# A change to a kernel

A Trainium2 kernel in raw Bass for eight cores. Each change is traced through the code before it is run; then its result is given, and at the end why.

## The reference

~~~python
import math
import jax, jax.numpy as jnp
from jax import lax
import numpy as np
D_MODEL = 1024
BATCH = 4
SEQ = 4096
DEPTH = 1
MLA_HEADS = 8
MLA_Q_RANK = 256
MLA_KV_RANK = 128
MLA_NOPE = 64
MLA_ROPE = 32
MLA_V = 64
SWA_Q_HEADS = 16
SWA_KV_HEADS = 2
SWA_HEAD = 64
WINDOW = 128
BLOCK = 128
REL_BUCKETS = 32
REL_MAX_DIST = 128
D_FF = 4 * D_MODEL
ROPE_THETA = 10000.0
EPS = 1e-6
IN_SIZES = (MLA_Q_RANK, MLA_KV_RANK, MLA_ROPE,
            SWA_Q_HEADS * SWA_HEAD, SWA_KV_HEADS * SWA_HEAD, SWA_KV_HEADS * SWA_HEAD,
            D_MODEL, D_MODEL)
D_IN = sum(IN_SIZES)
kernel_name = "hybrid_mla_swa_gated_adaln_block"
def rmsnorm(x, g):
    xf = x.astype(jnp.float32)
    y = xf * lax.rsqrt(jnp.mean(xf * xf, axis=-1, keepdims=True) + EPS)
    return (y * g.astype(jnp.float32)).astype(x.dtype)
def modulate(h, shift, scale):
    return h * (1 + scale[:, None, :]) + shift[:, None, :]
def apply_rope(t, pos):
    half = t.shape[-1] // 2
    inv = ROPE_THETA ** (-jnp.arange(half, dtype=jnp.float32) / half)
    ang = pos.astype(jnp.float32)[..., None] * inv
    cos = jnp.cos(ang)[:, :, None, :]
    sin = jnp.sin(ang)[:, :, None, :]
    t1 = t[..., :half].astype(jnp.float32)
    t2 = t[..., half:].astype(jnp.float32)
    return jnp.concatenate([t1 * cos - t2 * sin, t1 * sin + t2 * cos], axis=-1).astype(t.dtype)
def rel_bucket(rel):
    n = jnp.maximum(rel, 0)
    max_exact = REL_BUCKETS // 2
    nf = jnp.maximum(n, 1).astype(jnp.float32)
    large = max_exact + (jnp.log(nf / max_exact) / math.log(REL_MAX_DIST / max_exact)
                         * (REL_BUCKETS - max_exact)).astype(jnp.int32)
    large = jnp.minimum(large, REL_BUCKETS - 1)
    return jnp.where(n < max_exact, n, large)
def mla_attention(q_lat, kv_lat, k_rope_raw, pos, g_q, g_kv, w_uq, w_ukv):
    B, S, _ = q_lat.shape
    q = jnp.einsum('bsr,rhd->bshd', rmsnorm(q_lat, g_q), w_uq)
    q_nope = q[..., :MLA_NOPE]
    q_pe = apply_rope(q[..., MLA_NOPE:], pos)
    kv = jnp.einsum('bsr,rhd->bshd', rmsnorm(kv_lat, g_kv), w_ukv)
    k_nope = kv[..., :MLA_NOPE]
    v = kv[..., MLA_NOPE:]
    k_pe = apply_rope(k_rope_raw[:, :, None, :], pos)[:, :, 0, :]
    scale = (MLA_NOPE + MLA_ROPE) ** -0.5
    nblk = S // BLOCK
    qn = q_nope.reshape(B, nblk, BLOCK, MLA_HEADS, MLA_NOPE).transpose(1, 0, 2, 3, 4)
    qp = q_pe.reshape(B, nblk, BLOCK, MLA_HEADS, MLA_ROPE).transpose(1, 0, 2, 3, 4)
    k_idx = jnp.arange(S)
    def one_block(args):
        i, qn_i, qp_i = args
        s = (jnp.einsum('bqhd,bkhd->bhqk', qn_i, k_nope)
             + jnp.einsum('bqhd,bkd->bhqk', qp_i, k_pe)).astype(jnp.float32) * scale
        q_idx = i * BLOCK + jnp.arange(BLOCK)
        mask = k_idx[None, :] <= q_idx[:, None]
        s = jnp.where(mask[None, None], s, -jnp.inf)
        p = jax.nn.softmax(s, axis=-1).astype(v.dtype)
        return jnp.einsum('bhqk,bkhd->bqhd', p, v)
    out = lax.map(one_block, (jnp.arange(nblk), qn, qp))
    return out.transpose(1, 0, 2, 3, 4).reshape(B, S, MLA_HEADS * MLA_V)
def swa_attention(q, k, v, pos, sinks, rel_bias):
    B, S = q.shape[0], q.shape[1]
    nblk = S // BLOCK
    G = SWA_Q_HEADS // SWA_KV_HEADS
    qb = q.reshape(B, nblk, BLOCK, SWA_KV_HEADS, G, SWA_HEAD)
    def band(t):
        tb = t.reshape((B, nblk, BLOCK) + t.shape[2:])
        pad = [(0, 0), (1, 0)] + [(0, 0)] * (tb.ndim - 2)
        prev = jnp.pad(tb, pad)[:, :-1]
        return jnp.concatenate([prev, tb], axis=2)
    kb, vb = band(k), band(v)
    s = jnp.einsum('bnqhgd,bnkhd->bnhgqk', qb, kb).astype(jnp.float32) * (SWA_HEAD ** -0.5)
    pq = pos.reshape(B, nblk, BLOCK)
    pk = band(pos)
    bucket = rel_bucket(pq[..., :, None] - pk[..., None, :])
    bias = rel_bias[:, bucket]
    bias = bias.reshape((SWA_KV_HEADS, G) + bias.shape[1:]).transpose(2, 3, 0, 1, 4, 5)
    s = s + bias.astype(jnp.float32)
    a = jnp.arange(BLOCK)[:, None]
    b = jnp.arange(2 * BLOCK)[None, :]
    dist = BLOCK + a - b
    band_ok = (dist >= 0) & (dist < WINDOW)
    blk = jnp.arange(nblk)[:, None, None]
    k_ok = (blk * BLOCK - BLOCK + b[None]) >= 0
    mask = band_ok[None] & k_ok
    s = jnp.where(mask[None, :, None, None], s, -jnp.inf)
    sink = jnp.broadcast_to(
        sinks.reshape(SWA_KV_HEADS, G)[None, None, :, :, None, None].astype(jnp.float32),
        s.shape[:-1] + (1,))
    p = jax.nn.softmax(jnp.concatenate([s, sink], axis=-1), axis=-1)[..., :-1]
    out = jnp.einsum('bnhgqk,bnkhd->bnqhgd', p.astype(vb.dtype), vb)
    return out.reshape(B, S, SWA_Q_HEADS * SWA_HEAD)
def setup_inputs(seed: int = 0) -> dict:
    key = jax.random.key(seed)
    ks = jax.random.split(key, 24)
    f32 = jnp.float32
    nrm = lambda k, shape, s: jax.random.normal(k, shape, f32) * s
    x = jax.random.normal(ks[0], (BATCH, SEQ, D_MODEL), f32)
    c = jax.random.normal(ks[1], (BATCH, D_MODEL), f32)
    start = jax.random.randint(ks[2], (BATCH, 1), 0, 1024, dtype=jnp.int32)
    positions = start + jnp.arange(SEQ, dtype=jnp.int32)[None, :]
    return {
        "x": x,
        "c": c,
        "positions": positions,
        "rel_bias": nrm(ks[3], (SWA_Q_HEADS, REL_BUCKETS), 0.5),
        "ada_w": nrm(ks[4], (DEPTH, D_MODEL, 6 * D_MODEL), 0.5 * D_MODEL ** -0.5),
        "ada_b": nrm(ks[5], (DEPTH, 6 * D_MODEL), 0.02),
        "ln_mix_g": 1.0 + nrm(ks[6], (DEPTH, D_MODEL), 0.01),
        "w_in": nrm(ks[7], (DEPTH, D_MODEL, D_IN), D_MODEL ** -0.5),
        "b_gate": nrm(ks[8], (DEPTH, 2 * D_MODEL), 0.02),
        "mla_q_norm_g": 1.0 + nrm(ks[9], (DEPTH, MLA_Q_RANK), 0.01),
        "mla_kv_norm_g": 1.0 + nrm(ks[10], (DEPTH, MLA_KV_RANK), 0.01),
        "w_uq": nrm(ks[11], (DEPTH, MLA_Q_RANK, MLA_HEADS, MLA_NOPE + MLA_ROPE), MLA_Q_RANK ** -0.5),
        "w_ukv": nrm(ks[12], (DEPTH, MLA_KV_RANK, MLA_HEADS, MLA_NOPE + MLA_V), MLA_KV_RANK ** -0.5),
        "swa_sinks": nrm(ks[13], (DEPTH, SWA_Q_HEADS), 0.5),
        "w_o_mla": nrm(ks[14], (DEPTH, MLA_HEADS * MLA_V, D_MODEL), (MLA_HEADS * MLA_V) ** -0.5),
        "w_o_swa": nrm(ks[15], (DEPTH, SWA_Q_HEADS * SWA_HEAD, D_MODEL), (SWA_Q_HEADS * SWA_HEAD) ** -0.5),
        "w_o": nrm(ks[16], (DEPTH, D_MODEL, D_MODEL), D_MODEL ** -0.5),
        "ln_mlp_g": 1.0 + nrm(ks[17], (DEPTH, D_MODEL), 0.01),
        "w_ff1": nrm(ks[18], (DEPTH, D_MODEL, D_FF), D_MODEL ** -0.5),
        "w_ff2": nrm(ks[19], (DEPTH, D_FF, D_MODEL), D_FF ** -0.5),
        "ln_final_g": 1.0 + nrm(ks[20], (D_MODEL,), 0.01),
    }
def reference(x, c, positions, rel_bias, ada_w, ada_b, ln_mix_g, w_in, b_gate,
              mla_q_norm_g, mla_kv_norm_g, w_uq, w_ukv, swa_sinks, w_o_mla, w_o_swa, w_o,
              ln_mlp_g, w_ff1, w_ff2, ln_final_g):
    B, S, D = x.shape
    HQ, HKV = SWA_Q_HEADS, SWA_KV_HEADS
    bounds = []
    acc = 0
    for sz in IN_SIZES[:-1]:
        acc += sz
        bounds.append(acc)
    for l in range(DEPTH):
        mod = jax.nn.silu(c) @ ada_w[l] + ada_b[l]
        sh1, sc1, ga1, sh2, sc2, ga2 = jnp.split(mod, 6, axis=-1)
        h = modulate(rmsnorm(x, ln_mix_g[l]), sh1, sc1)
        proj = h @ w_in[l]
        q_lat, kv_lat, k_rope, q_s, k_s, v_s, gl_a, gl_b = jnp.split(proj, bounds, axis=-1)
        y_mla = mla_attention(q_lat, kv_lat, k_rope, positions,
                              mla_q_norm_g[l], mla_kv_norm_g[l], w_uq[l], w_ukv[l])
        y_swa = swa_attention(q_s.reshape(B, S, HQ, SWA_HEAD),
                              k_s.reshape(B, S, HKV, SWA_HEAD),
                              v_s.reshape(B, S, HKV, SWA_HEAD),
                              positions, swa_sinks[l], rel_bias)
        g_a = jax.nn.sigmoid(gl_a + b_gate[l, :D])
        g_b = jax.nn.sigmoid(gl_b + b_gate[l, D:])
        merged = g_a * (y_mla @ w_o_mla[l]) + g_b * (y_swa @ w_o_swa[l])
        x = x + ga1[:, None, :] * (merged @ w_o[l])
        h = modulate(rmsnorm(x, ln_mlp_g[l]), sh2, sc2)
        u = jnp.square(jax.nn.relu(h @ w_ff1[l]))
        x = x + ga2[:, None, :] * (u @ w_ff2[l])
    return rmsnorm(x, ln_final_g)
~~~

## The kernel

This version passes the check below. Parts that the changes do not touch are left out, as marked.

~~~python
import math
from contextlib import ExitStack
import numpy as np
import concourse.bass as bass
import concourse.mybir as mybir
from concourse.bass_utils import run_bass_kernel_spmd
F32 = mybir.dt.float32
BF16 = mybir.dt.bfloat16
I32 = mybir.dt.int32
AF = mybir.ActivationFunctionType
ALU = mybir.AluOpType
D = 1024
S_LEN = 4096
T = 2048
# ... lines 15 to 24 left out
class Sched:
# ... lines 26 to 197 left out
    def _filter(self, e, evs):
        best = {}
        for (key, val) in evs:
            if key[0] == "eng":
                src = key[1]
# ... lines 203 to 219 left out
    def op(self, e, fn, reads=(), writes=(), sig=True, cost=0.5):
        if self.cap is not None:
            self.cap.append((self.op, (e, fn), {"reads": reads, "writes": writes, "sig": sig}, e, tuple(reads),
                             tuple(writes), sig, cost, 0))
            return
        waits = self._deps(e, reads, writes)
        if not sig:
            self.pending[e][0].extend(reads)
            self.pending[e][1].extend(writes)
            self.prog[e].append((waits, fn, None))
            return
        if self.cnt[e] >= EPOCH:
            self.epoch[e] += 1
            self.cnt[e] = 0
        self.cnt[e] += 1
        key = ("eng", e, self.epoch[e])
        ev = (key, self.cnt[e])
        pr, pw = self.pending[e]
        self._commit(ev, list(reads) + pr, list(writes) + pw)
        self.pending[e] = ([], [])
        self.prog[e].append((waits, fn, (key, 1)))
    def dma(self, e, out, in_, semkey, reads=(), writes=(), group=False, **kw):
        if self.cap is not None:
            nb = out.size() * (2 if out.dtype == BF16 else 4)
            self.cap.append((self.dma, (e, out, in_, semkey), dict(kw, reads=reads, writes=writes, group=group), e,
                             tuple(reads), tuple(writes), True, 0.9 if e == "pool" else 0.05, nb))
            return
        key = ("dma", semkey)
        if group:
            waits = [w for w in self._deps(e, reads, writes) if w[0] != key]
        else:
            waits = self._deps(e, reads, writes)
            prev = self.dma_cnt.get(key, 0)
            if prev > 0 and self.seen[e].get(key, -1) < prev and all(w[0] != key for w in waits):
                waits.append((key, prev))
                self.seen[e][key] = prev
        self.dma_cnt[key] = self.dma_cnt.get(key, 0) + 16
        ev = (key, self.dma_cnt[key])
        if group:
            self.seen[e].pop(key, None)
        self._commit(ev, reads, writes)
        def fn(eng, out=out, in_=in_, kw=kw):
            return eng.dma_start(out=out, in_=in_, **kw)
        self.prog[e].append((waits, fn, (key, 16)))
# ... lines 264 to 309 left out
class Arena:
    def __init__(self, base, limit, plan=None):
        self.base = base
# ... lines 313 to 315 left out
    def alloc(self, nbytes, p0, p1, names=""):
        nbytes = (nbytes + 63) // 64 * 64
        i = len(self.reqs)
        self.reqs.append((nbytes, p0, p1))
        if self.plan is None:
            return self.base
        assert self.plan["reqs"][i] == (nbytes, p0, p1), "allocation sequence changed between passes"
        off = self.plan["offs"][i]
        if names:
            self.sched.region(off, nbytes, names.split())
        return off
# ... lines 327 to 345 left out
    def solve(self):
        idx = range(len(self.reqs))
        R = self.reqs
# ... lines 349 to 360 left out
def build_program(plan=None):
    nc = bass.Bass("TRN2", target_bir_lowering=False)
    def din(name, shape, dt=F32):
        return nc.dram_tensor(name, list(shape), dt, kind="ExternalInput").ap()
    xo_d = din("xo", [D, T])
    xs_d = din("xs", [D, T])
# ... lines 367 to 388 left out
    scr_d = nc.dram_tensor("scr", [16, 384], F32).ap()
    with ExitStack() as st:
        S = Sched(nc, st)
        ARENA_BYTES = 207 * 1024
        arena = st.enter_context(nc.sbuf_tensor("arena", [128, ARENA_BYTES // 2], BF16))
        psum_all = st.enter_context(nc.psum_tensor("psb", [128, 4096], F32))
        A = Arena(0, ARENA_BYTES, plan)
        A.sched = S
        S.live = plan is not None
        def V(off, dt, nelem, shape=None, parts=(0, 128)):
            esz = 2 if dt == BF16 else 4
            v = arena[parts[0]:parts[1], off // 2:(off + nelem * esz) // 2]
            if dt != BF16:
                v = v.bitcast(dt)
            if shape is not None:
                names = " ".join("d%d" % i for i in range(len(shape)))
                kw = {"d%d" % i: shape[i] for i in range(len(shape))}
                v = v.rearrange("p (%s) -> p %s" % (names, names), **kw)
            return v
        def PS(i):
            return psum_all[:, 512 * i:512 * i + 512]
# ... lines 410 to 420 left out
        def mm(out, lhsT, rhs, start, stop, R, Wr, sig=None):
            if sig is None:
                sig = stop
            S.op("pe", lambda e: e.matmul(out, lhsT=lhsT, rhs=rhs, start=start, stop=stop),
                 reads=R, writes=Wr, sig=sig,
                 cost=cost_of("pe", out, lhsT))
        def act(out, in_, func, R, Wr, **kw):
            S.op("act", lambda e: e.activation(out=out, in_=in_, func=func, **kw), reads=R, writes=Wr,
                 cost=cost_of("act", out))
        def tt(eng, out, in0, in1, op, R, Wr):
            S.op(eng, lambda e: e.tensor_tensor(out=out, in0=in0, in1=in1, op=op), reads=R, writes=Wr,
                 cost=cost_of(eng, out, in0, in1))
        def ts(eng, out, in0, s1, s2, op0, op1, R, Wr):
            if s2 is None:
                S.op(eng, lambda e: e.tensor_scalar(out=out, in0=in0, scalar1=s1, scalar2=None, op0=op0),
                     reads=R, writes=Wr, cost=cost_of(eng, out, in0))
            else:
                S.op(eng, lambda e: e.tensor_scalar(out=out, in0=in0, scalar1=s1, scalar2=s2, op0=op0, op1=op1),
                     reads=R, writes=Wr, cost=cost_of(eng, out, in0))
        def stt(out, in0, scalar, in1, op0, op1, R, Wr):
            S.op("dve", lambda e: e.scalar_tensor_tensor(out=out, in0=in0, scalar=scalar, in1=in1, op0=op0, op1=op1),
                 reads=R, writes=Wr, cost=cost_of("dve", out, in0, in1))
        def cp(eng, out, in_, R, Wr):
            S.op(eng, lambda e: e.tensor_copy(out=out, in_=in_), reads=R, writes=Wr, cost=cost_of(eng, out, in_))
# ... lines 445 to 465 left out
        gm1 = cons(F32, 8)
# ... lines 467 to 481 left out
        sh1 = modT[:, 0:8]
# ... lines 483 to 486 left out
        S.dma("sp", cT, ct_d, "c0", writes=["cT"])
        S.dma("sp", small, small_d, "c3", writes=["small"])
# ... lines 489 to 491 left out
        for tg in range(4):
            S.dma("sp", posi[32 * tg:32 * tg + 32, :],
                  pos_d[:, RW * tg:RW * tg + RW].partition_broadcast(32), "c10", writes=["posi"], group=True)
        S.dma("sp", adab, adab_d, "c1", writes=["adab"])
        S.dma("sp", gains, gains_d, "c2", writes=["gains"])
# ... lines 497 to 502 left out
        S.dma("sp", wkvxf, kc_src(win_d, 0, QC + KVC), "wkvx", writes=["wkvxf"])
        S.dma("sp", hv, hv_d, "c4", writes=["hv"])
        S.dma("sp", relT[0:32, :], relT_d, "c5", writes=["relT"])
        S.dma("sp", eoh[0:32, :], eoh_d, "c6", writes=["eoh"])
        for gg in range(2):
            S.dma("sp", esink[64 * gg:64 * gg + 64, :], sinks_d[:, 8 * gg:8 * gg + 8].partition_broadcast(64), "c8",
                  writes=["esink"], group=True)
        o_ada0 = A.alloc(4 * 8192, 0, 0, "ada0")
        ada0 = [V(o_ada0 + i * 8192, BF16, 8 * 512, [8, 512]) for i in range(4)]
        for i in range(4):
            S.dma("pool", ada0[i], kc_src(adaw_d, 512 * i, 512 * i + 512), ("ada0", i), writes=[("ada0", i)])
# ... lines 514 to 516 left out
        NXB = 4
        o_xst = A.alloc(NXB * 8 * 512 * 2, 0, 1, "xst")
        xbs = [V(o_xst + i * 8 * 512 * 2, BF16, 8 * 512, [8, 512]) for i in range(NXB)]
        seq = [(own, g) for g in range(4) for own in (True, False)]
        def x_load(i):
            own, g = seq[i]
            src = xo_d if own else xs_d
            S.dma("pool", xbs[i % NXB], src.rearrange("(kc p) n -> p kc n", p=128)[:, :, 512 * g:512 * g + 512],
                  ("xst", i % NXB), writes=[("xst", i % NXB)])
# ... lines 526 to 532 stand in the diff
        act(scT, cT, AF.Silu, ["cT"], ["scT"])
        def ada_mm(i, w, wkey):
            for jj in range(4):
                j = 4 * i + jj
                for kc in range(8):
                    mm(PS(7)[:, j:j + 1], w[:, kc, 128 * jj:128 * jj + 128], scT[:, kc:kc + 1], kc == 0, kc == 7,
                       [wkey, "scT"], [("ps", 7)])
            tt("dve", modT[:, 4 * i:4 * i + 4], PS(7)[:, 4 * i:4 * i + 4], adab[:, 4 * i:4 * i + 4], ALU.add,
               [("ps", 7), "adab"], [("mod", i) if i < 4 else "mod2"])
        o_tabO = A.alloc(T * 4, 0, 3, "tabO")
        o_tabX = A.alloc(T * 4, 0, 1, "tabX")
        tabO = V(o_tabO, F32, T)
        tabX = V(o_tabX, F32, T)
# ... lines 546 to 549 left out
        cp("dve", posf, posi, ["posi"], ["posf"])
        for col in range(2):
            ts("dve", angt, posf, ropec[:, 0:1], ropec[:, 1 + col:2 + col], ALU.mult, ALU.add,
               ["posf", "small"], ["angt"])
            ts("dve", kf, angt, 1.0 / TWO_PI, None, ALU.mult, None, ["angt"], ["kf"])
            cp("dve", posi, kf, ["kf"], ["kint", "posi"])
            cp("dve", kf, posi, ["kint"], ["kf"])
            stt(angt, kf, -CW1, angt, ALU.mult, ALU.add, ["kf", "angt"], ["angt"])
            stt(angt, kf, -CW2, angt, ALU.mult, ALU.add, ["kf", "angt"], ["angt"])
            ts("dve", kf, angt, math.pi, -TWO_PI, ALU.is_gt, ALU.mult, ["angt"], ["kf"])
            tt("dve", angt, angt, kf, ALU.add, ["angt", "kf"], ["angt"])
            ts("dve", kf, angt, -math.pi, TWO_PI, ALU.is_lt, ALU.mult, ["angt"], ["kf"])
            tt("dve", angt, angt, kf, ALU.add, ["angt", "kf"], ["angt"])
            ts("dve", angt, angt, math.pi, -math.pi, ALU.min, ALU.max, ["angt"], ["angt"])
            act(rtab[col], angt, AF.Sin, ["angt"], [("rtab", col)])
            p0 = 64 * col
            for tg in range(4):
                src = rtab[col][32 * tg:32 * tg + 32, :]
                cs = slice(RW * (tg % 2), RW * (tg % 2) + RW)
                if tg < 2:
                    for rep in range(2):
                        S.dma("sp", tabO[p0 + 32 * rep:p0 + 32 * rep + 32, cs], src, ("tabO", col),
                              reads=[("rtab", col)], writes=[("tabO", col)], group=True)
                else:
                    S.dma("sp", tabX[p0:p0 + 32, cs], src, ("tabX", col), reads=[("rtab", col)],
                          writes=[("tabX", col)], group=True)
# ... lines 576 to 578 left out
        S.dma("sp", wukvf, wukv_d, "wukv", reads=[("xst", 0)], writes=["wukvf"])
        S.dma("sp", wuqf, wuq_d.rearrange("(kc p) n -> p kc n", p=128), "wuq", writes=["wuqf"])
# ... lines 581 to 585 left out
        mm(PS(6)[0:16, 0:128], relT[0:32, :], eoh[0:32, :], True, True, ["relT", "eoh"], [("ps", 6)])
        for i in range(4):
            ada_mm(i, ada0[i], ("ada0", i))
        MODS = [("mod", i) for i in range(4)]
        memset("pool", wtab[0:16, :], NEG * 8.0, ["wtab"])
        act(wtab[0:16, 127:255], PS(6)[0:16, 0:128], AF.Copy, [("ps", 6)], ["wtab"], scale=8.0)
        S.dma("sp", scr_d, wtab[0:16, :], "c11", reads=["wtab"], writes=["scr"])
        act(esink, esink, AF.Exp, ["esink"], ["esink"])
        stt(gm1, modT[:, 8:16], 1.0, g1T, ALU.add, ALU.mult, [("mod", 2), ("mod", 3), "gains"], ["gm1"])
        bvk = cons(F32, 4)
        blk_of = ((0, 0, 128), (1, 128, 128), (2, 256, 128), (3, 384, 96))
        for (col, c0, M) in blk_of:
            for kc in range(8):
                mm(PS(6)[0:M, col:col + 1], wkvxf[:, kc, c0:c0 + M], sh1[:, kc:kc + 1], kc == 0, kc == 7,
                   ["wkvxf", ("mod", 0), ("mod", 1)], [("ps", 6)])
            cp("dve", bvk[0:M, col:col + 1], PS(6)[0:M, col:col + 1], [("ps", 6)], ["bvk"])
        o_wx = A.alloc(8 * (KVC + QC) * 2, 0, 1, "wx")
        wx = V(o_wx, BF16, 8 * (KVC + QC), [8, KVC + QC])
        for kc in range(8):
            ts("dve", wx[:, kc, :], wkvxf[:, kc, :], gm1[:, kc:kc + 1], None, ALU.mult, None,
               ["wkvxf", "gm1"], [("wx", kc)])
        ts("dve", wukv, wukvf, gkvT[:, 0:1], None, ALU.mult, None, ["wukvf", "small"], ["wukv"])
# ... lines 608 to 614 stand in the diff
        o_rs1 = A.alloc(512 * 4, 0, 1, "rstd1")
        sq1 = [V(o_sq1 + i * 8192, BF16, 8 * 512, [8, 512]) for i in range(2)]
        rstd1 = V(o_rs1, F32, 512)
        o_rown = A.alloc(T * 4, 0, 3, "rown")
        rown = V(o_rown, F32, T)
# ... lines 620 to 622 left out
            o_ = o_kt + i * (1024 + 3 * 2048)
            kts[i]["sqk"] = V(o_, BF16, 512)
            for q_, nm in enumerate(("rk", "tkv", "t12")):
                kts[i][nm] = V(o_ + 1024 + 2048 * q_, F32, 512)
        o_qt = A.alloc(2 * 512 * 2 + 3 * 2048, 1, 1, "sqq rq tq")
# ... lines 628 to 634 stand in the diff
        rt2 = V(o_rr2 + 2048, F32, 512)
# ... lines 636 to 642 stand in the diff
        R2 = slice(64, 96)
        HA = slice(0, 64)
        HB = slice(64, 128)
# ... lines 646 to 652 stand in the diff
            b = j % 2
            for q in range(4):
                blk = 4 * G + q
                mm(PS(pb)[:, 128 * q:128 * q + 128], kvn[:, 128 * blk:128 * blk + 128],
                   wukv[:, 512 + 128 * j:640 + 128 * j], True, True, ["wukv", ("kvn", G)], [("ps", pb)], sig=(q == 3))
            dst = Vb[b][:, 4 * G:4 * G + 4, :].rearrange("p a (s c) -> p a s c", c=64)[:, :, 0:3:2, :]
            src = PS(pb)[:, :].rearrange("p (a s c) -> p a s c", a=4, s=2)
            if eng == "act":
                act(dst, src, AF.Copy, [("ps", pb)], [("V%d" % b, G)])
            else:
                cp("dve", dst, src, [("ps", pb)], [("V%d" % b, G)])
        def k_build(j, G, pb, engs=("dve", "dve")):
            b = j % 2
            cs = slice(512 * G, 512 * G + 512)
            mm(PS(pb)[:, :], wukv[:, 128 * j:128 * j + 128], kvn[:, cs], True, True, ["wukv", ("kvn", G)], [("ps", pb)])
            for e, hs in ((0, HA), (1, HB)):
                if engs[e] == "act":
                    act(Kb[b][e][HA, cs], PS(pb)[hs, :], AF.Copy, [("ps", pb)], [("K%d" % b, e, G)])
                else:
                    cp("dve", Kb[b][e][HA, cs], PS(pb)[hs, :], [("ps", pb)], [("K%d" % b, e, G)])
        def q_tile(j, e):
            return (Qe[j], ("Qe", j)) if e == 0 else (Qo[j % 2], ("Qo", j % 2))
        def qn_build(j, g, pb, engs=("dve", "dve")):
            cs = slice(512 * g, 512 * g + 512)
            for kc in range(2):
                mm(PS(pb)[:, :], wuq[:, kc, 256 * j:256 * j + 128], qn[:, kc, cs], kc == 0, kc == 1,
                   ["wuq", ("qn", g)], [("ps", pb)])
            for e, hs in ((0, HA), (1, HB)):
                qt, qk = q_tile(j, e)
                if engs[e] == "act":
                    act(qt[HA, cs], PS(pb)[hs, :], AF.Copy, [("ps", pb)], [qk + (g, 0)])
                else:
                    cp("dve", qt[HA, cs], PS(pb)[hs, :], [("ps", pb)], [qk + (g, 0)])
        def qr_build(j, g, pb):
            cs = slice(512 * g, 512 * g + 512)
            for kc in range(2):
                mm(PS(pb)[:, :], wuq[:, kc, 256 * j + 128:256 * j + 256], qn[:, kc, cs], kc == 0, kc == 1,
                   ["wuq", ("qn", g)], [("ps", pb)])
            tt("dve", rt1[HA, :], PS(pb)[HA, :], tabO[HA, cs], ALU.mult, [("ps", pb), ("tabO", 0)], ["rt1"])
            tt("dve", rt2[HA, :], PS(pb)[HB, :], tabO[HB, cs], ALU.mult, [("ps", pb), ("tabO", 1)], ["rt2"])
            for e in range(2):
                qt, qk = q_tile(j, e)
                rs_ = slice(32 * e, 32 * e + 32)
                tt("dve", qt[R2, cs], rt1[rs_, :], rt2[rs_, :], ALU.add, ["rt1", "rt2"], [qk + (g, 1)])
        def x_group(i):
            own, g = seq[i]
            xb = xbs[i % NXB]
            xk = ("xst", i % NXB)
            sq = sq1[i % 2]
            G = g if own else 4 + g
            cs = slice(512 * g, 512 * g + 512)
            ks = slice(512 * G, 512 * G + 512)
            act(sq[:, 0:4, :], xb[:, 0:4, :], AF.Square, [xk], [("sq1", i % 2, 0)])
            if own:
                act(sq[:, 4:8, :], xb[:, 4:8, :], AF.Square, [xk], [("sq1", i % 2, 1)])
            else:
                tt("dve", sq[:, 4:8, :], xb[:, 4:8, :], xb[:, 4:8, :], ALU.mult, [xk], [("sq1", i % 2, 1)])
            for kc in range(8):
                mm(PS(0)[:, :], ones_bf, sq[:, kc, :], kc == 0, kc == 7, [("sq1", i % 2, kc // 4), "ones_bf"], [("ps", 0)])
# ... lines 712 to 716 left out
            if not own:
                cp("dve", rh[:, 2 * g:2 * g + 2, :], rstd1.rearrange("p (q a b) -> p q a b", a=2, b=128)[:, :, 0, :],
                   [rkey], [("rh", g)])
# ... lines 720 to 766 left out
        def ho_step(n):
            kc, hc = n // 2, n % 2
            cs = slice(1024 * hc, 1024 * hc + 1024)
            xb = xf[n % 2]
            xk = ("xf", n % 2)
            tt("pool", xb, xb, rown[:, cs], ALU.mult, [xk, ("rown", 2 * hc), ("rown", 2 * hc + 1)], [xk])
            ts("pool", ho[:, kc, cs], xb, gm1[:, kc:kc + 1], sh1[:, kc:kc + 1], ALU.mult, ALU.add,
               [xk, "gm1", ("mod", 0), ("mod", 1)], [("ho", 2 * hc, kc), ("ho", 2 * hc + 1, kc)])
            if n + 2 < 16:
                ho_load(n + 2)
# ... lines 777 to 791 left out
        def slot_key(s):
            return ("ring", s) if s < NSLOT else "ring%d" % s
        class Ring:
# ... lines 795 to 812 left out
            def pump(self):
                while self.next_load < len(pieces):
# ... lines 815 to 820 left out
                    for (shape, parts, col0, src) in pieces[i]:
                        S.dma("pool", slot_view(s, shape, parts, col0), src, ("ring", s), writes=[slot_key(s)],
                              group=(len(pieces[i]) > 1))
# ... lines 824 to 862 left out
        for (b, e) in ((0, 1), (1, 0), (1, 1)):
            S.dma("sp", Kb[b][e][R2, :], Kb[0][0][R2, :], ("kpe", b, e), reads=[("Kpe0", 0, G) for G in range(8)],
                  writes=[("Kpe%d" % b, e, G) for G in range(8)] if (b, e) != (0, 0) else [])
        def ada_piece(i):
            s = RING.slot(PI_ADA[i])
            ada_mm(i, slot_view(s, [8, 512]), slot_key(s))
            RING.release(PI_ADA[i])
# ... lines 870 to 884 stand in the diff
                for i in range(2):
                    w = 512 - 128 * i
                    us.append([(4 * c + i, 0, w, 128 * i, 0), (16 + 4 * c + i, 512, w, 128 * i, 1 + i % 2)])
                us.append([(4 * c + 2, 0, 256, 256, 0), (16 + 4 * c + 2, 256, 256, 256, 1),
                           (4 * c + 3, 512, 128, 384, 0), (16 + 4 * c + 3, 640, 128, 384, 2)])
# ... lines 890 to 892 left out
        u_acc = {}
        actr = [0]
        def mla_front(k):
            h, c, first, last, u = units[k]
            j, e, b = h // 2, h % 2, (h // 2) % 2
            if first:
                u_acc[(h, c)] = ACC[actr[0] % 3]
# ... lines 900 to 902 left out
            for (t, off, w, qo, mk) in u:
                out = PS(sb + off // 512)[:, off % 512:off % 512 + w]
                mm(out, Kb[b][e][0:96, 128 * t:128 * t + 128], qt[0:96, 512 * c + qo:512 * c + 512], True, mk is None,
                   [("K%d" % b, e, t // 4), ("Kpe%d" % b, e, t // 4), qk + (c, 0), qk + (c, 1)],
                   [("ps", sb + off // 512)])
                if mk is not None:
                    mm(PS(sb + off // 512)[:, off % 512:off % 512 + 128], ident_bf, masks[:, mk, :], False, True,
                       ["ident", "masks"], [("ps", sb + off // 512)])
            pi = k % NP
            src = psum_all[:, 512 * sb:512 * sb + 1024]
            dst = Pt[pi]
            if u[0][2] == 384:
                src = src.rearrange("p (a b) -> p a b", a=2)[:, :, 0:384]
                dst = dst.rearrange("p (a b) -> p a b", a=2)[:, :, 0:384]
            elif len(u) == 4:
                src = src[:, 0:768]
                dst = dst[:, 0:768]
            act(dst, src, AF.Exp, [("ps", sb), ("ps", sb + 1)], [("P", pi)], scale=SC_MLA)
        def mla_back(k):
            h, c, first, last, u = units[k]
            j, e = h // 2, h % 2
            ab = u_acc[(h, c)]
            pi = k % NP
            for n_, (t, off, w, qo, mk) in enumerate(u):
                mm(PS(ab)[:, qo:512], v_lhs(t, h), Pt[pi][:, off:off + w], first and n_ == 0, last and n_ == len(u) - 1,
# ... lines 928 to 943 stand in the diff
                steps.append(("K", j, 0.22, 1.2, lambda j=j, G=G: k_build(j, G, 7)))
                steps.append(("K", j, 0.4, 0.7, lambda j=j, G=G: v_build(j, G, 7)))
            for g in range(4):
                steps.append(("Q", j, 0.44, 1.2, lambda j=j, g=g: qn_build(j, g, 7)))
                steps.append(("Q", j, 0.44, 2.6, lambda j=j, g=g: qr_build(j, g, 7)))
        pe_t = [0.0]
        dve_t = [0.0]
        def do_step():
            kind, ix, pc, dc, fn = steps.pop(0)
# ... lines 953 to 969 stand in the diff
                h, c, first, last, u = units[k - 2]
# ... lines 971 to 1017 stand in the diff
        o_yswa = A.alloc(8 * T * 2, 4, 5, "yswa")
        o_rs = A.alloc(4 * 512 * 4, 4, 4, "rs")
        o_Ps = A.alloc(4 * 512 * 2, 4, 4, "Ps")
        Ps = [V(o_Ps + i * 1024, BF16, 512) for i in range(4)]
        pctr = [0]
        qsT = V(o_qs, BF16, 4 * T, [4, T])
        ksT = V(o_ks, BF16, T)
        kprev = V(o_ks + T * 2, BF16, T)
        vs = V(o_vs, BF16, 16 * 128, [16, 128])
        vprev = V(o_vs + 16 * 128 * 2, BF16, 16 * 128, [16, 128])
        yswa = V(o_yswa, BF16, 8 * T, [8, T])
        def qs_project(i2):
            s = RING.slot(PI_QS[i2])
            w = slot_view(s, [8, 512])
            for mcl in range(4):
                for g in range(4):
                    pb = (mcl * 4 + g) % 4
                    for kc in range(8):
                        mm(PS(pb)[:, :], w[:, kc, 128 * mcl:128 * mcl + 128], ho[:, kc, 512 * g:512 * g + 512],
                           kc == 0, kc == 7, [slot_key(s), ("ho", g, kc)], [("ps", pb)])
                    if g % 2 == 0:
                        act(qsT[:, mcl, 512 * g:512 * g + 512], PS(pb)[:, :], AF.Copy, [("ps", pb)], ["qsT"])
# ... lines 1040 to 1049 stand in the diff
            cs = slice(512 * g, 512 * g + 512)
            pb = 4 + g % 2
            for kc in range(8):
                mm(PS(pb)[:, :], wkv2[:, kc, 0:128], ho[:, kc, cs], kc == 0, kc == 7,
                   [slot_key(s), ("ho", g, kc)], [("ps", pb)])
            cp("dve", ksT[:, cs], PS(pb)[:, :], [("ps", pb)], ["ksT"])
            pb = 6 + g % 2
            for j in range(4):
                for kc in range(8):
# ... lines 1059 to 1067 stand in the diff
            if nm == "k":
                P4 = prev.rearrange("p (q a b) -> p q a b", a=2, b=128)
                O4 = own.rearrange("p (q a b) -> p q a b", a=2, b=128)
                H4 = halo.rearrange("p (q b) -> p q b", b=128)
                hk, ok_, pk = "khalo", "ksT", "kprev"
            else:
                P4 = prev.rearrange("p (q a) b -> p q a b", a=2)
                O4 = own.rearrange("p (q a) b -> p q a b", a=2)
                H4 = halo
                hk, ok_, pk = "vhalo", "vs", "vprev"
            ts("dve", P4[:, :, 0, :], H4, s0, None, ALU.mult, None, [hk, "hv"], [pk])
            ts("dve", P4[:, :, 1, :], H4, s1, None, ALU.mult, None, [hk, "hv"], [pk])
            stt(P4[:, 1:8, 0, :], O4[:, 0:7, 1, :], s1, P4[:, 1:8, 0, :], ALU.mult, ALU.add, [ok_, "hv", pk], [pk])
            stt(P4[:, :, 1, :], O4[:, :, 0, :], s0, P4[:, :, 1, :], ALU.mult, ALU.add, [ok_, "hv", pk], [pk])
# ... lines 1082 to 1087 stand in the diff
        sitems = [(n, half, sel) for half in range(2) for n in range(16) for sel in range(2)]
        s_pi = {}
        sdef = []
        def swa_front(i):
            n, half, sel = sitems[i]
            qcols = slice(128 * n, 128 * n + 128)
            kt, kk = ((kprev, "kprev"), (ksT, "ksT"))[sel]
            if n == 0 and sel == 0 and half == 1:
                qs_project(1)
                RING.release(PI_QS[1])
            sb = [2 * (i % 2) + gg for gg in range(2)]
            for gg in range(2):
                rp = slice(64 * gg, 64 * gg + 64)
                mm(PS(sb[gg])[:, :], kt[rp, qcols], qsT[rp, 0:4, qcols], True, False, [kk, "qsT"],
                   [("ps", sb[gg])])
            s_pi[i] = []
            for gg in range(2):
                h0 = 8 * gg + 4 * half
                mm(PS(sb[gg])[:, :], antiI, bias8[:, sel, h0:h0 + 4, :], False, True, ["antiI", "bias8"],
# ... lines 1107 to 1110 left out
                act(Ps[pi], PS(sb[gg])[:, :], AF.Exp, [("ps", sb[gg])], [("Ps", pi)], scale=0.125)
        def swa_back(i, now):
            n, half, sel = sitems[i]
            qcols = slice(128 * n, 128 * n + 128)
            ab = 4 + n % 2
            sumb = 6 + n % 2
            vt, vk = ((vprev, "vprev"), (vs, "vs"))[sel]
            for gg in range(2):
                pi = s_pi[i][gg]
                rp = slice(64 * gg, 64 * gg + 64)
                mm(PS(ab)[rp, :], vt[:, n, rp], Ps[pi], sel == 0, sel == 1, [vk, ("Ps", pi)], [("ps", ab)])
            for gg in range(2):
                pi = s_pi[i][gg]
                rp = slice(64 * gg, 64 * gg + 64)
                lhs1 = hones if (n == 0 and sel == 0) else ones_bf[:, 0:64]
                mm(PS(sumb)[rp, :], lhs1, Ps[pi], sel == 0, sel == 1, ["hones", "ones_bf", ("Ps", pi)],
                   [("ps", sumb)])
            if sel == 1:
                ri = n % 4
                rs = V(o_rs + ri * 2048, F32, 512)
                def stage_n(ri=ri, rs=rs, sumb=sumb, half=half):
                    tt("dve", rs.rearrange("p (a b) -> p a b", a=4), PS(sumb)[:, :].rearrange("p (a b) -> p a b", a=4),
                       esink[:, 4 * half:4 * half + 4].unsqueeze(2).broadcast_to([128, 4, 128]), ALU.add,
                       [("ps", sumb), "esink"], [("rs", ri)])
                    act(rs, rs, AF.Ln, [("rs", ri)], [("rs", ri)])
                    act(rs, rs, AF.Exp, [("rs", ri)], [("rs", ri)], scale=-1.0)
                sdef.append((now + 1, stage_n))
                def stage_y(ab=ab, half=half, qcols=qcols, ri=ri, rs=rs):
                    tt("dve", yswa[:, 4 * half:4 * half + 4, qcols],
                       PS(ab)[:, :].rearrange("p (a b) -> p a b", a=4),
                       rs.rearrange("p (a b) -> p a b", a=4), ALU.mult,
                       [("ps", ab), ("rs", ri)], ["yswa"])
# ... lines 1143 to 1165 left out
        for m in range(8):
# ... lines 1167 to 1171 left out
            for g in range(4):
# ... lines 1173 to 1193 left out
                act(gB, PS(pbase + 1)[:, :], AF.Sigmoid, [("ps", pbase + 1), "small"], [("gB", tb)],
                    bias=bgT[:, 8 + m:9 + m])
# ... lines 1196 to 1209 left out
        def tail_ones(g, pb):
# ... lines 1211 to 1213 left out
            act(rst[g % 2], PS(pb)[:, :], AF.Ln, [("ps", pb), "epst"], [("rst", g % 2)],
                scale=1.0 / D, bias=epst[:, 0:1])
# ... lines 1216 to 1266 left out
        def ff1_tile(w, s, fg0, fc, fl, g):
# ... lines 1268 to 1276 left out
            act(rl, PS(pb)[:, :], AF.Relu, [("ps", pb), ("b1T", fg0)], [("rl", rb)],
                bias=b1T[:, fg0 + fl:fg0 + fl + 1])
# ... lines 1279 to 1327 left out
        S.final_wait("sp", [("out", g, q) for g in range(4) for q in range(4)])
# ... lines 1329 to 1433 left out
        m["masks"] = _mask_tiles(half)
# ... lines 1435 to 1446 left out
~~~

## The check

Each version is built for the chip and then run in the instruction-level simulator with its race detector on. The run must end, and the outputs must be finite and agree with the reference within bounds. A version can fail by a data race, a semaphore race, a deadlock, NaN or inf, wrong values, a read of memory that it has not written, or a refusal by the build. The simulator fills memory that was never written with NaN and refuses most reads of bytes that still belong to an earlier tile. The race detector takes semaphore waits and drains, with what follows from them, as order. Queue order serves between TensorE's matmuls and transposes, except in the row-tile case below; on another engine it does not order a compute instruction's write after an earlier compute instruction's read, whatever the distance. It also counts as data races, when nothing orders them, two engines on one PSUM bank and 32-partition quadrant, reads included; two matmuls from different row tiles of one tiling mode into one bank and quadrant; and two Pool instructions in which different Q7 cores both read or both write the same 16 partitions, the cores being counted from each operand's start partition. A wait on an engine's compute instruction covers its earlier compute instructions. Most reads of SBUF or PSUM bytes last written under another tensor's name are refused, padding included.

## Change 1, to the kernel above

~~~diff
--- before.py
+++ after.py
@@ -526,7 +526,7 @@
         for i in range(NXB):
             x_load(i)
         S.dma("pool", ident_bf, ident_d, "c9", writes=["ident"])
-        o_mask = A.alloc(3 * 128 * 2, 0, 3, "masks")
+        o_mask = A.alloc(3 * 128 * 2, 0, 3.5, "masks")
         masks = V(o_mask, BF16, 3 * 128, [3, 128])
         S.dma("pool", masks, masks_d.rearrange("m p n -> p m n"), "c13", writes=["masks"])
         S.dma("pool", antiI, antiI_d, "c7", writes=["antiI"])
@@ -608,7 +608,7 @@
         for kc in range(2):
             ts("dve", wuq[:, kc, :], wuqf[:, kc, :], gqT[:, kc:kc + 1], None, ALU.mult, None, ["wuqf", "small"], ["wuq"])
         o_kvn = A.alloc(S_LEN * 2, 1, 3, "kvn")
-        o_K = [A.alloc(2 * S_LEN * 2, 1 + 2 * b, 3, "K%d Kpe%d" % (b, b)) for b in range(2)]
+        o_K = [A.alloc(2 * S_LEN * 2, 1 + 2 * b, 3 + 0.5 * b, "K%d Kpe%d" % (b, b)) for b in range(2)]
         kvn = V(o_kvn, BF16, S_LEN)
         Kb = [[V(o_K[b] + e * S_LEN * 2, BF16, S_LEN) for e in range(2)] for b in range(2)]
         o_sq1 = A.alloc(2 * 8 * 512 * 2, 0, 1, "sq1")
@@ -628,7 +628,7 @@
         sqq = V(o_qt, BF16, 2 * 512, [2, 512])
         rq = V(o_qt + 2048, F32, 512)
         tq = [V(o_qt + 4096 + 2048 * i, F32, 512) for i in range(2)]
-        o_rh = A.alloc(8 * 128 * 4, 1, 4, "rh")
+        o_rh = A.alloc(8 * 128 * 4, 1, 3.5, "rh")
         rh = V(o_rh, F32, 8 * 128, [8, 128])
         o_rr2 = A.alloc(2 * 2048, 1, 3, "rt1 rt2")
         rt1 = V(o_rr2, F32, 512)
@@ -636,7 +636,7 @@
         o_qn = A.alloc(2 * T * 2, 1, 3, "qn")
         qn = V(o_qn, BF16, 2 * T, [2, T])
         o_Qe = A.alloc(4 * T * 2, 1, 5, "Qe")
-        o_Qo = A.alloc(2 * T * 2, 1, 3, "Qo")
+        o_Qo = A.alloc(2 * T * 2, 1, 3.5, "Qo")
         Qe = [V(o_Qe + i * T * 2, BF16, T) for i in range(4)]
         Qo = [V(o_Qo + i * T * 2, BF16, T) for i in range(2)]
         R0 = slice(0, 32)
@@ -646,7 +646,7 @@
         def rstd_of(dst, key, pb, n):
             act(dst, PS(pb)[:, :], AF.Ln, [("ps", pb), "epst"], [key], scale=1.0 / n, bias=epst[:, 0:1])
             act(dst, dst, AF.Exp, [key], [key], scale=-0.5)
-        o_V = [A.alloc(32 * 192 * 2, 1 + 2 * b, 3, "V%d" % b) for b in range(2)]
+        o_V = [A.alloc(32 * 192 * 2, 1 + 2 * b, 3 + 0.5 * b, "V%d" % b) for b in range(2)]
         Vb = [V(o_V[b], BF16, 32 * 192, [32, 192]) for b in range(2)]
         memset("pool", Vb[0][:, :, 64:128], 1.0, [("V0", "one")])
         def v_build(j, G, pb, eng="dve"):
@@ -870,15 +870,15 @@
         SC_MLA = 96.0 ** -0.5
         memset("pool", Vb[1][:, :, 64:128], 1.0, [("V1", "one")])
         NP = 3
-        o_P = A.alloc(NP * 1024 * 2, 3, 3, "P")
-        o_rr = A.alloc(512 * 4, 3, 3, "rr")
+        o_P = A.alloc(NP * 1024 * 2, 3, 3.5, "P")
+        o_rr = A.alloc(512 * 4, 3, 3.5, "rr")
         Pt = [V(o_P + i * 2048, BF16, 1024) for i in range(NP)]
         rr = [V(o_rr, F32, 512)]
         def v_lhs(t, h):
             return Vb[(h // 2) % 2][:, t, 64 * (h % 2):64 * (h % 2) + 128]
         units = []
-        for h in range(8):
-            for c in range(4):
+        for j in range(4):
+            for h, c in [(2 * j + e, c) for c in range(4) for e in range(2)]:
                 us = []
                 for t in range(4 * c):
                     us.append([(t, 0, 512, 0, None), (16 + t, 512, 512, 0, None)])
@@ -928,16 +928,22 @@
                    [("V%d" % (j % 2), t // 4), ("V%d" % (j % 2), "one"), ("P", pi)], [("ps", ab)], sig=(n_ == len(u) - 1))
             if last:
                 cs = slice(512 * c, 512 * c + 512)
-                ri = 0
                 hy, hs = ((HA, HB), (HB, HA))[e]
-                if h == 0:
-                    act(rr[ri][hy, :], PS(ab)[hs, :], AF.Ln, [("ps", ab)], [("rr", ri)])
-                    act(rr[ri][hy, :], rr[ri][hy, :], AF.Exp, [("rr", ri)], [("rr", ri)], scale=-1.0)
+                R = rr[0]
+                def scale_y(e_, ab_):
+                    hy_ = (HA, HB)[e_]
+                    tt("dve", Qe[j][hy_, cs], PS(ab_)[hy_, :], R[hy_, :], ALU.mult,
+                       [("ps", ab_), ("rr", e_)], [("Qe", j, c, 0), ("Qe", j, c, 1)])
+                if c % 2 == 1:
+                    act(R[hy, :], PS(ab)[hs, :], AF.Ln, [("ps", ab)], [("rr", e)])
+                    if e == 1:
+                        act(R, R, AF.Exp, [("rr", 0), ("rr", 1)], [("rr", 0), ("rr", 1)], scale=-1.0)
+                        scale_y(0, u_acc[(h - 1, c)])
+                        scale_y(1, ab)
                 else:
-                    S.op("dve", lambda e_, ri=ri, ab=ab, hy=hy, hs=hs: e_.reciprocal(out=rr[ri][hy, :], in_=PS(ab)[hs, :]),
-                         reads=[("ps", ab)], writes=[("rr", ri)])
-                tt("dve", Qe[j][hy, cs], PS(ab)[hy, :], rr[ri][hy, :], ALU.mult,
-                   [("ps", ab), ("rr", ri)], [("Qe", j, c, 0), ("Qe", j, c, 1)])
+                    S.op("dve", lambda e_, ab=ab, hy=hy, hs=hs: e_.reciprocal(out=R[hy, :], in_=PS(ab)[hs, :]),
+                         reads=[("ps", ab)], writes=[("rr", e)])
+                    scale_y(e, ab)
         steps = []
         for j in range(1, 4):
             for G in range(8):
@@ -953,17 +959,49 @@
             pe_t[0] += pc
             dve_t[0] = max(dve_t[0], pe_t[0]) + dc
             fn()
+        o_bias = A.alloc(2 * 16 * 128 * 2, 3.5, 4, "bias8")
+        bias8 = V(o_bias, BF16, 2 * 16 * 128, [2, 16, 128])
+        o_xh = A.alloc(2 * 1024 * 4, 3.5, 3.5, "xh")
+        xh = [V(o_xh + i * 4096, F32, 1024) for i in range(2)]
+        o_hx = A.alloc(8 * 1024 * 2, 3.5, 4, "hx")
+        hx = V(o_hx, BF16, 8 * 1024, [8, 1024])
+        o_halo = A.alloc(2 * 8 * 128 * 2, 4, 4, "khalo vhalo")
+        khalo = V(o_halo, BF16, 8 * 128)
+        vhalo = V(o_halo + 8 * 128 * 2, BF16, 8 * 128, [8, 128])
+        def late_loads():
+            halo_load(0)
+            halo_load(1)
+            for sel, base in ((0, 255), (1, 127)):
+                for hq in range(4):
+                    src = bass.AP(scr_d.tensor, base - 127 + 4 * hq * 384, [[1, 128], [384, 4], [1, 128]])
+                    S.dma("pool", bias8[:, sel, 4 * hq:4 * hq + 4, :], src, "c12", reads=["scr"], writes=["bias8"],
+                          group=True)
+        def halo_load(kc):
+            S.dma("sp", xh[kc % 2].rearrange("p (q b) -> p q b", b=128), xs_d[128 * kc:128 * kc + 128, :].rearrange(
+                "p (q a b) -> p q a b", a=2, b=128)[:, :, 0, :], ("xh", kc % 2), writes=[("xh", kc % 2)])
+        def halo_step(kc):
+            xb = xh[kc % 2]
+            xk = ("xh", kc % 2)
+            tt("pool", xb, xb, rh.rearrange("p q b -> p (q b)"), ALU.mult, [xk] + [("rh", G) for G in range(4)], [xk])
+            ts("pool", hx[:, kc, :], xb, gm1[:, kc:kc + 1], sh1[:, kc:kc + 1], ALU.mult, ALU.add,
+               [xk, "gm1", ("mod", 0), ("mod", 1)], [("hx", kc)])
+            if kc + 2 < 8:
+                halo_load(kc + 2)
         for k in range(len(units) + 2):
             if k < len(units):
                 h, c, first, last, u = units[k]
                 if first and c == 0 and h % 2 == 0 and h > 0:
                     while steps and steps[0][1] <= h // 2:
                         do_step()
-                if first and c == 2:
+                if first and c == 0 and h == 6:
+                    late_loads()
+                if first and c == 3:
                     ada_piece(4 + h)
                     pe_t[0] += 0.8
-                if first and c in (1, 3):
-                    ho_step(2 * h + c // 2)
+                if first and h < 4:
+                    ho_step(4 * h + c)
+                if first and h >= 6:
+                    halo_step(4 * (h - 6) + c)
                 mla_front(k)
                 pe_t[0] += 0.00042 * sum(x[2] for x in u)
             if k >= 2:
@@ -971,47 +1009,25 @@
                 mla_back(k - 2)
                 pe_t[0] += 0.00042 * sum(x[2] for x in u)
                 if last:
-                    dve_t[0] = max(dve_t[0], pe_t[0]) + (0.8 if h == 0 else 4.1)
+                    dve_t[0] = max(dve_t[0], pe_t[0]) + (4.1 if c % 2 == 0 else 1.5 * (h % 2))
                 if steps and dve_t[0] <= pe_t[0] and h // 2 + 1 >= steps[0][1]:
                     do_step()
         assert not steps
         stt(gm2, modT[:, 32:40], 1.0, g2T, ALU.add, ALU.mult, ["mod2", "gains"], ["mod2"])
         cp("dve", sh2b, modT[:, 24:32], ["mod2"], ["sh2b"])
-        o_bias = A.alloc(2 * 16 * 128 * 2, 4, 4, "bias8")
-        bias8 = V(o_bias, BF16, 2 * 16 * 128, [2, 16, 128])
-        for sel, base in ((0, 255), (1, 127)):
-            for hq in range(4):
-                src = bass.AP(scr_d.tensor, base - 127 + 4 * hq * 384, [[1, 128], [384, 4], [1, 128]])
-                S.dma("pool", bias8[:, sel, 4 * hq:4 * hq + 4, :], src, "c12", reads=["scr"], writes=["bias8"], group=True)
-        o_xh = A.alloc(8 * 1024 * 2, 4, 4, "xh")
-        xh = V(o_xh, BF16, 8 * 1024, [8, 8, 128])
-        o_hx = A.alloc(8 * 256 * 4 + 2 * 8 * 256 * 2, 4, 4, "htmp hx")
-        htmp = V(o_hx, F32, 8 * 256, [8, 2, 128])
-        hx = [V(o_hx + 8 * 256 * 4 + i * 4096, BF16, 8 * 256, [8, 256]) for i in range(2)]
-        o_halo = A.alloc(2 * 8 * 128 * 2, 4, 4, "khalo vhalo")
-        khalo = V(o_halo, BF16, 8 * 128)
-        vhalo = V(o_halo + 8 * 128 * 2, BF16, 8 * 128, [8, 128])
-        def halo_h(G):
-            for q in range(2):
-                tt("dve", htmp[:, :, q, :], xh[:, :, 2 * G + q, :],
-                   rh[:, 2 * G + q, :].unsqueeze(1).broadcast_to([128, 8, 128]), ALU.mult,
-                   ["xh", ("rh", G)], [("htmp", q)])
+        def halo_mm(P):
+            pb = 4 + P % 2
             for kc in range(8):
-                act(hx[G % 2][:, kc, :], htmp[:, kc, :, :].rearrange("p a b -> p (a b)"), AF.Identity,
-                    [("htmp", 0), ("htmp", 1), "gm1", ("mod", 0), ("mod", 1)], [("hx", G % 2)], scale=gm1[:, kc:kc + 1], bias=sh1[:, kc:kc + 1])
-        def halo_mm(G):
-            h_ = hx[G % 2]
-            hk_ = ("hx", G % 2)
-            pb = 4 + G % 2
-            for kc in range(8):
-                mm(PS(pb)[:, 0:256], wkv2[:, kc, 0:128], h_[:, kc, :], kc == 0, kc == 7, [slot_key(s), hk_], [("ps", pb)])
-            for q in range(2):
+                mm(PS(pb)[:, :], wkv2[:, kc, 0:128], hx[:, kc, 512 * P:512 * P + 512], kc == 0, kc == 7,
+                   [slot_key(s), ("hx", kc)], [("ps", pb)])
+            cp("dve", khalo[:, 512 * P:512 * P + 512], PS(pb)[:, :], [("ps", pb)], ["khalo"])
+            pb = 6 + P % 2
+            for q in range(4):
                 for kc in range(8):
-                    mm(PS(pb)[:, 256 + 128 * q:384 + 128 * q], h_[:, kc, 128 * q:128 * q + 128], wkv2[:, kc, 128:256],
-                       kc == 0, kc == 7, [slot_key(s), hk_], [("ps", pb)])
-            cp("dve", khalo[:, 256 * G:256 * G + 256], PS(pb)[:, 0:256], [("ps", pb)], ["khalo"])
-            cp("dve", vhalo[:, 2 * G:2 * G + 2, :], PS(pb)[:, 256:512].rearrange("p (a b) -> p a b", a=2),
-               [("ps", pb)], ["vhalo"])
+                    mm(PS(pb)[:, 128 * q:128 * q + 128], hx[:, kc, 512 * P + 128 * q:512 * P + 128 * q + 128],
+                       wkv2[:, kc, 128:256], kc == 0, kc == 7, [slot_key(s), ("hx", kc)], [("ps", pb)])
+            act(vhalo[:, 4 * P:4 * P + 4, :], PS(pb)[:, :].rearrange("p (a b) -> p a b", a=4), AF.Copy,
+                [("ps", pb)], ["vhalo"])
         o_qs = A.alloc(4 * T * 2, 4, 4, "qsT")
         o_ks = A.alloc(2 * T * 2, 4, 4, "ksT kprev")
         o_vs = A.alloc(2 * 16 * 128 * 2, 4, 4, "vs vprev")
@@ -1040,10 +1056,6 @@
                     else:
                         cp("dve", qsT[:, mcl, 512 * g:512 * g + 512], PS(pb)[:, :], [("ps", pb)], ["qsT"])
         S.capture()
-        for kc in range(8):
-            S.dma("pool", xh[:, kc, :, :], xs_d[128 * kc:128 * kc + 128, :].rearrange(
-                "p (q a b) -> p q a b", a=2, b=128)[:, :, 0, :], "xh", writes=["xh"], group=True)
-        qs_project(0)
         s = RING.slot(PI_KSVS)
         wkv2 = slot_view(s, [8, 256])
         for g in range(4):
@@ -1059,9 +1071,8 @@
                     mm(PS(pb)[:, 128 * j:128 * j + 128], ho[:, kc, 512 * g + 128 * j:512 * g + 128 * j + 128],
                        wkv2[:, kc, 128:256], kc == 0, kc == 7, [slot_key(s), ("ho", g, kc)], [("ps", pb)])
             act(vs[:, 4 * g:4 * g + 4, :], PS(pb)[:, :].rearrange("p (a b) -> p a b", a=4), AF.Copy, [("ps", pb)], ["vs"])
-        for G in range(4):
-            halo_h(G)
-            halo_mm(G)
+        for P in range(2):
+            halo_mm(P)
         s0 = hv[:, 0:1]
         s1 = hv[:, 1:2]
         for (prev, own, halo, nm) in ((kprev, ksT, khalo, "k"), (vprev, vs, vhalo, "v")):
@@ -1082,6 +1093,7 @@
         o_hones = A.alloc(64 * 2, 4, 4, "hones")
         hones = V(o_hones, BF16, 64)
         ts("dve", hones, ones_bf[:, 0:64], s0, None, ALU.mult, None, ["ones_bf", "hv"], ["hones"])
+        qs_project(0)
         S.arrange()
         RING.release(PI_QS[0])
         RING.release(PI_KSVS)
~~~

### Trace

1. Diff hunks in order.
 - `masks`: life 0–3 becomes 0–3.5.
 - `o_K`, `o_V`: set b=0 ends at 3, set b=1 at 3.5.
 - `rh`: end 4 becomes 3.5.
 - `Qo`: end 3 becomes 3.5.
 - `P`, `rr`: 3–3.5. `units` is reordered: pair j outer, then c, then e.
 - `mla_back`: for odd c, Ln per head and one joint Exp over `R`; for even c, a DVE reciprocal. Keys `("rr", 0)` and `("rr", 1)`.
 - New `bias8`, `xh` (two F32 [1024] slots), `hx` and halo at 3.5 or 4, with `late_loads`, `halo_load` and `halo_step`. New triggers for `ada_piece`, `ho_step` and `halo_step`.
 - Cost estimate changed; old bias, xh, htmp and hx code removed; `halo_mm` works on 512 columns in banks 4/5 and 6/7.
 - `qs_project(0)` moves behind the k/v projection and the `hones` write; the xh loads in the capture are gone.

2. Unit order. `for h, c in [(2 * j + e, c) for c in range(4) for e in range(2)]` gives, for j=0: (0,0), (1,0), (0,1), (1,1), (0,2), (1,2), (0,3), (1,3). Each (h,c) has one unit with `first` true. For j=3 it gives (6,0), (7,0), (6,1), (7,1), and so on. The reused `j` is rebound by later loops. How `us` is appended is left out.

3. Do the output writes destroy queries still needed? `scale_y` writes `Qe[j][hy_, cs]`. Head 2j reads rows 0:96 of `Qe[j]` in columns of chunk c. The e=1 write covers rows 64:128 of the same chunk, so it hits the rope rows. All fronts of (2j,c) are emitted before the last back of (2j+1,c), and the write names `("Qe", j, c, 0)` and `("Qe", j, c, 1)`, which the fronts read. Other chunks are not touched. No damage here.

4. Accumulators. `u_acc[(h, c)] = ACC[actr[0] % 3]` rotates three banks. The odd-c head e=0 keeps bank a until e=1 ends; e=1 has b, (c+1,e=0) has the third, and (c+1,e=1) returns to a. The first back into a is emitted after both `scale_y` calls, of which the e=0 one reads a under its `("ps", ab_)` key. The rotation is sufficient.

5. `R` operands. e=0 writes `R[HA]` from `PS(ab)[HB]`, e=1 writes `R[HB]` from `PS(ab)[HA]`. The Exp over all 128 partitions names both keys and follows both Ln. `scale_y(0)` multiplies HA of its bank by `R[HA]`, the reciprocal of that head's sum. The lambda binds `ab`, `hy`, `hs` by default, and `R` is always `rr[0]`. Operands are legal: one PSUM tensor input each, and the output is in SBUF.

6. K/V/Q double buffers. Steps for j+1 are allowed when units[k-2] is in pair j, so the backs of pair j-1, which used the same set, are already emitted. The forced builds at a pair's start write set j%2, last used by pair j-2. Consistent.

7. `ada_piece(4 + h)` at c==3: within pair 0 it runs for h=0 then 1, then 2, 3, …, 7. Ascending, pieces 4 to 11, as before.

8. `ho_step(4 * h + c)` for `h < 4`. Does n stay ascending? From step 2: (0,0)→0, (1,0)→4, (0,1)→1, (1,1)→5, (0,2)→2, (1,2)→6, (0,3)→3, (1,3)→7, then 8, 12, 9, 13, 10, 14, 11, 15. The body takes `xb = xf[n % 2]` and ends with `ho_load(n + 2)`. The old expression `2 * h + c // 2` in the old order gave 0, 1, 2, …, 15, which that two-slot prefetch needs. The body of `ho_load` is left out, so the same pattern is traced in the printed halo code next.

9. `halo_step(4 * (h - 6) + c)` runs as kc = 0, 4, 1, 5, 2, 6, 3, 7. `late_loads` puts row block 0 in `xh[0]` and block 1 in `xh[1]`.
 - kc=0: uses block 0, then `halo_load(2)` fills `xh[0]` with block 2.
 - kc=4: `xh[0]` holds block 2; it is scaled by `gm1[:, 4:5]` and `sh1[:, 4:5]` and stored in `hx[:, 4, :]`. Then block 6 is loaded.
 - kc=1: uses block 1, correct; loads block 3.
 - kc=5: uses block 3; loads block 7.
 - kc=2: uses block 6; loads block 4.
 - kc=6: uses block 4; no load.
 - kc=3: uses block 7; loads block 5.
 - kc=7: uses block 5.
 Six of eight feature blocks of `hx` hold another block's x.

10. Does tracking repair this? The reads name `("xh", kc % 2)` and the load writes the same key, so each step waits for the latest load into the slot. That makes the accesses ordered, with no race, and fixes the wrong content. All bytes are finite x values and the slots are always written. `halo_mm` contracts `wkv2[:, kc, :]` with `hx[:, kc, :]`, so the mismatched rows enter `khalo` and `vhalo`, then `kprev`, `vprev` and the SWA output.

11. The same arithmetic for `ho`, if `ho_load` fills `xf[n % 2]` as its call implies: n=4 takes n=2's data, which is kc=1, into `ho[:, 2, 0:1024]`. That would corrupt every projection taken from `ho` too. Step 9 is enough without it.

12. `late_loads` position. It is called at k = first unit of h=6, before `mla_back(k - 2)` and `mla_back(k - 1)`, which belong to h=4 or 5 and read `V0`. `V0` ends at 3, `bias8`, `xh` and `hx` begin at 3.5, so the planner may overlay them. In that case `V0` is still to be read after its bytes are given to a new use. Offsets are not printed, so this stays possible.

13. Space. New at 3.5: 8192 + 8192 + 16384 = 32768 bytes. Ending at 3, among others: K0 16384, V0 12288, kvn 8192, qn 8192, rt1/rt2 4096 = 49152. No growth at that point; a total cannot be formed.

14. Tail. `halo_mm` reads `hx` under `("hx", kc)`, written by `halo_step`, and its banks 4–7 are keyed. `s` there is the `PI_KSVS` slot, since `qs_project` has its own `s`. `rh` is last read in `halo_step`, inside 3.5. `qsT` is written before the first `swa_front`.

15. Weighing. The order fault of step 9 is certain on every schedule, raises no race or hang, and yields finite numbers unrelated to the right ones. The overlay of step 12 is only possible. The forecast is a finished run whose outputs miss the reference.

Verdict before the run: it gives wrong values (chance of passing: 3 in 100).

### Result

The version gave wrong values.

~~~text
output 0 (4, 4096, 1024): relative error 5.753e-02 (under 2e-2 is asked for); farthest at (0, 5, 262): -0.6129669547080994 for 0.43405523896217346
~~~

## Trying a fix

Step 9 found this fault for `halo_step`, and step 11 likely for `ho_step`. The farthest element, (0, 5, 262), -0.6129669547080994 for 0.43405523896217346, is in sequence block 0, whose previous block `k_ok` masks, which points to `ho`. Both indices must count 0, 1, 2, … in trigger order, as each two-slot prefetch assumes.

~~~diff
--- before.py
+++ after.py
@@ -1000,7 +1000,7 @@
                     pe_t[0] += 0.8
                 if first and h < 4:
-                    ho_step(4 * h + c)
+                    ho_step(8 * (h // 2) + 2 * c + h % 2)
                 if first and h >= 6:
-                    halo_step(4 * (h - 6) + c)
+                    halo_step(2 * c + h - 6)
                 mla_front(k)
                 pe_t[0] += 0.00042 * sum(x[2] for x in u)
~~~

The triggers now give 0 to 15 for `ho_step` and 0 to 7 for `halo_step`, each once and ascending, so every slot holds the block its step names. Allocations and the number of operations stay the same. The remaining risk is step 12's overlay of `V0`; the first run showed no race, no NaN and a largest miss near 1 at an early position, which speaks against it. A pass is expected. Chance of passing: 88 in 100.

The patched version passed the check.

The pass confirms that the two expressions together repair the kernel; the patched version was not run on a chip. Neither changed line was run alone, so the share of `ho_step` is not proven, and its "every slot holds the block" rests on the left-out `ho_load`. The patch cures the fault: it changes which block each step takes, adds no wait, and keeps the new unit order, the halo work inside the loop and all lifetimes.

## Why change 1 failed

A helper that reads slot n % 2 and then loads n + 2 needs the even values of n in ascending order with none skipped, and the odd values likewise; how the two series interleave does not matter for the contents. Counting 0, 1, 2, … is enough for this, but it is more than the two-slot prefetch needs, so "must count" in the fix is too strict. The rule follows from the bodies of `halo_step` and `ho_step`. Before the change, `ho_step(2 * h + c // 2)` under h outer and c inner met it, and the halo code held all eight blocks of `xh` at once. The keys cannot supply the rule: the fault is in which data is addressed, so a chip would take the same wrong blocks.

The trace in hindsight. The forecast was right. Step 9 decided it: its order and its count of wrong blocks both recount correctly. Step 11 rested on the unprinted `ho_load`; the patched version changes that call as well, which fits the guess without testing it alone. Step 8 overstates one point: the prefetch does not need the full sequence 0 to 15, only the order within each slot. Step 2 relied on left-out lines for `first`. Step 12's possible overlay of `V0` by `bias8`, `xh` or `hx` rested on unprinted offsets. The patched version leaves `late_loads` and those lifetimes unchanged and passes, so the doubt did not decide this result. Whether the regions overlap stays unseen.

To carry over. When a loop nest is reordered, write out the emitted sequence of every index derived from its variables, and check it against any helper that reads slot n % 2 and prefetches n + 2. Dependency keys order such accesses but do not check which block the slot holds.
